# A change to a kernel

A Trainium2 kernel in raw Bass. Each change is traced through the code before it is run; then its result is given, and at the end why.

## The inputs

From the reference program:

~~~python
D_MODEL = 1024
BATCH = 1
SEQ = 256
DEPTH = 2
HEAD_DIM = 64
ATT_HEADS = D_MODEL // 128
ATT_WIDTH = ATT_HEADS * HEAD_DIM
DILATED_CONFIGS = ((128, 1), (512, 4), (2048, 16))
BLOCK = 128
ROPE_THETA = 10000.0
RWKV_HEAD = 64
RWKV_HEADS = D_MODEL // 128
RWKV_WIDTH = RWKV_HEADS * RWKV_HEAD
DECAY_LORA = 64
AAA_LORA = 64
GATE_LORA = 128
RWKV_COLS = 3 * RWKV_WIDTH + DECAY_LORA + AAA_LORA + GATE_LORA
GMLP_CHUNK = 128
GMLP_GROUPS = 8
GMLP_WIDTH = D_MODEL // 2
GMLP_GROUP_DIM = GMLP_WIDTH // GMLP_GROUPS
N_BRANCH = 3
IN_COLS = 3 * ATT_WIDTH + RWKV_COLS + 2 * GMLP_WIDTH + N_BRANCH * D_MODEL
D_FF = 2816
CONV_WIDTH = 3
RMS_EPS = 1e-6
LN_EPS = 1e-5
GN_EPS = 64e-5
NSA_HEADS = 8
NSA_GROUPS = 2
NSA_HPG = NSA_HEADS // NSA_GROUPS
NSA_DH = 64
CMP_BLOCK = 32
CMP_STRIDE = 16
CMP_HIDDEN = 256
SEL_BLOCK = 64
SEL_TOPN = 16
WINDOW = 512
Q_BLOCK = 64
GLA_HEADS = 4
GLA_DK = 128
GLA_DV = 256
GLA_RANK = 16
GLA_TAU = 16.0
GLA_CHUNK = 64
REL_BUCKETS = 32
EPS = 1e-6
def setup_inputs(seed=0):
    out = dict(first_inputs(seed))
    for name, value in second_inputs(seed + 1).items():
        if name != "x":
            out[name + "_2"] = value
    return out
def setup_inputs(seed=0):
    import zlib
    import numpy as np
    out = dict(_drawn_inputs(seed))
    spreads = {}
    factors = {'rwkv_w_up': 5.965,
     'rwkv_a0': 7.378,
     'rwkv_k_k': 4.948,
     'rwkv_k_a': 3.848,
     'rwkv_gn_w': 6.13,
     'rwkv_gn_b': 8.0,
     'gmlp_ln_g': 8.0,
     'gmlp_ln_b': 44.264,
     'gmlp_b_s': 4.614,
     'ffn_conv_b': 6.586,
     'cmp_pos_k_2': 4.334,
     'gla_a_b_2': 2.988}
    for name, (base, spread) in spreads.items():
        noise = np.random.default_rng([zlib.crc32(name.encode()), seed]).standard_normal(out[name].shape)
        drawn = base * np.exp(spread * noise) if base else spread * noise
        out[name] = __import__('jax').numpy.asarray(drawn.astype(out[name].dtype))
    for name, factor in factors.items():
        out[name] = (out[name] * factor).astype(out[name].dtype)
    return out
~~~

## The kernel

This version passes the check below. Parts that the changes do not touch are left out, as marked.

~~~python
from contextlib import ExitStack, contextmanager
import numpy as np
import concourse.bass as bass
from concourse import mybir
ALU = mybir.AluOpType
ACT = mybir.ActivationFunctionType
AX = mybir.AxisListType
F32 = mybir.dt.float32
F32R = mybir.dt.float32r
P = 128
TOK = 256
NT = TOK // P
D = 1024
KD = D // P
DEPTH = 2
HEADS = 8
DH = 64
WIDTH = HEADS * DH
NB = WIDTH // P
D_FF = 2816
NF = D_FF // P
# ... lines 22 to 28 left out
DECAY = float(np.exp(-0.5))
RMS_EPS, LN_EPS, GN_EPS = 1e-6, 1e-5, 64e-5
NEG = -1e30
SLOTS = 2
# ... lines 33 to 38 stand in the diff
NG = GH * GV // P
CONSTS = ["ident", "blockones", "ones", "strict_up", "incl_up", "strict_lo"] + [f"level{i}" for i in range(6)] + ["lower0", "upper"]
def shape_constants():
    i = np.arange(P)
# ... lines 43 to 62 left out
    tiles = rows.reshape(NT, P, -1).transpose(1, 0, 2)
# ... lines 64 to 67 left out
    onehot = (np.arange(32)[:, None] == bucket[None, ::-1]).astype(np.float32)
# ... lines 69 to 71 left out
        self.sem, self.base = sem, 0
    def at(self, n):
        return self.base + n
class Steps(Signal):
    def __init__(self, sem):
        super().__init__(sem)
        self.moving = 0
# ... lines 79 to 82 left out
    def settle(self, eng):
        eng.wait_ge(self.sem, self.moving + self.base)
# ... lines 85 to 90 left out
    steps.moving = it * per
    yield
    assert steps.base - start == per, (steps.base - start, per)
    steps.moving = 0
# ... lines 95 to 109 left out
class Program:
    def __init__(self, nc, ctx):
        self.nc, self.ctx, self.flags = nc, ctx, {}
        self.chunk = self.group = self.phase = self.chunks = 0
# ... lines 114 to 118 left out
    def sem(self, name):
        return self.ctx.enter_context(self.nc.semaphore(name))
    def sb(self, name, shape, dtype=F32):
        return self.ctx.enter_context(self.nc.sbuf_tensor(name, shape, dtype))
    def flag(self, name):
        if name not in self.flags:
            self.flags[name] = Signal(self.sem(name))
        return self.flags[name]
    def all_flags(self):
        return [self.pe_steps, self.act_steps, self.dve_steps, self.pool_steps] + self.slot_landed + list(self.flags.values())
    def end_layer(self):
# ... lines 130 to 134 left out
        self.chunk = self.group = self.phase = 0
# ... lines 136 to 143 left out
    def _(pe):
        meet(pe)
    @block.scalar
    def _(act):
        meet(act)
    @block.vector
    def _(dve):
        meet(dve)
    @block.gpsimd
    def _(pool):
        meet(pool)
def stream(block, k, weights, n):
    k.chunks = n
    @block.sync
    def _(sp):
        split = k.flag("split_low")
        def one(i, j):
            if not isinstance(i, int) or i >= SLOTS:
                sp.wait_ge(split.sem, i + (1 - SLOTS))
            source = weights[bass.ds(i, 1)].rearrange("a p n -> (a p) n")
            sp.dma_start(k.slots[j % SLOTS][:], source).then_inc(k.slot_landed[j % SLOTS].sem, 16)
        repeat(sp, n, SLOTS, one, peel=SLOTS)
def split_high(act, k, n, parity):
# ... lines 167 to 170 left out
    if not isinstance(n, int) or n >= SLOTS:
        act.wait_ge(k.flag("slot_used").sem, n + (1 - SLOTS))
    k.nc.scalar.activation(k.high[slot][:], k.slots[slot][:], ACT.Copy).then_inc(k.flag("split_high").sem, 1)
def split_low(eng, k, n, parity):
# ... lines 175 to 177 left out
    eng.wait_ge(k.flag("split_high").sem, n + 1)
    eng.tensor_tensor(k.low[slot][:], k.slots[slot][:], k.high[slot][:].bitcast(F32),
                      ALU.subtract).then_inc(k.flag("split_low").sem, 1)
def slot_wait(pe, k, n, parity, shape):
    pe.wait_ge(k.flag("split_low").sem, n + 1)
    view = lambda s: s[:, :].rearrange("p (k n) -> p k n", k=shape)
    return view(k.high[parity % SLOTS]), view(k.low[parity % SLOTS])
def split_product(k, out, lhsT, rhs, start, stop):
    (lh, ll), (rh, rl) = lhsT, rhs
    nc_matmul(k, out, lh, rh, start, False)
    nc_matmul(k, out, lh, rl, False, False)
    return nc_matmul(k, out, ll, rh, False, stop)
# ... lines 190 to 198 left out
def product(block, k, kind, width, groups, ktiles=KD, moving=None, stationary=None,
            act=None, dve=None, dve_per=0, unroll=2, low="vector"):
    per = ktiles // 4 if kind == "token" else 1
    first, group0 = k.chunk, k.group
    used = k.flag("slot_used")
# ... lines 204 to 207 left out
    def _(pe):
        def step(i, j):
            ps = k.pair[(group0 + j) % 2]
            bank_wait(pe, k, i, evac)
            for h in range(per):
                wh, wl = slot_wait(pe, k, i * per + (first + h), first + j * per + h, nk)
                if kind == "token":
                    for kt in range(4):
                        for t in range(NT):
                            last = kt == 3 and h == per - 1
                            ins = split_product(k, ps[:, t, 0:width], stationary(4 * h + kt, t, i),
                                                (wh[:, kt, :], wl[:, kt, :]), kt == 0 and h == 0, last)
                else:
                    for b in range(width // P):
                        for kt in range(8):
                            cols = slice(b * P, (b + 1) * P)
                            ins = split_product(k, ps[:, 0, b * TOK:(b + 1) * TOK], (wh[:, kt, cols], wl[:, kt, cols]),
                                                moving(kt), kt == 0, kt == 7)
                ins.then_inc(used.sem, 1)
        repeat(pe, groups, unroll, step, peel=peel)
    def program(eng, fn, s, split, st, per_steps):
        def read_out(i, j):
            eng.wait_ge(used.sem, i * per + (first + per))
            fn(i, j, k.pair[(group0 + j) % 2]).then_inc(s.sem, 1)
# ... lines 232 to 242 left out
    def _(eng):
        program(eng, act, k.flag("act_evac"), split_high, None, 0)
    @block.vector
    def _(eng):
        if dve or low == "vector":
            program(eng, dve, k.flag("dve_evac"), split_low if low == "vector" else None, k.dve_steps, dve_per)
    @block.gpsimd
    def _(eng):
        if low == "gpsimd":
            program(eng, None, None, split_low, None, 0)
    k.chunk += per * groups
    k.group += groups
def nc_matmul(k, out, lhsT, rhs, start, stop):
    return k.nc.tensor.matmul(out, lhsT, rhs, start=start, stop=stop)
# ... lines 257 to 261 left out
def ffn(block, k, add, conv=None):
    first, group0, n = k.chunk, k.group, NF // 2
    assert n % 2 == 1
    used, hidden = k.flag("slot_used"), k.flag("hidden_ready")
    act_evac, dve_evac = k.flag("act_evac"), k.flag("dve_evac")
# ... lines 267 to 272 left out
    def _(pe):
# ... lines 274 to 276 left out
        def down(i, j, parity):
            pe.wait_ge(hidden.sem, i + hidden.at(1))
            n_ = i * 3 + (first + 4) if not (isinstance(i, int) and i == n - 1) else first + 3 * n - 1
            wh, wl = slot_wait(pe, k, n_, parity, 2)
            for kk in range(2):
                for t in range(NT):
                    tok = slice(kk * TOK + t * P, kk * TOK + (t + 1) * P)
                    hh, hl = k.hid_high[:, j % 2, tok], k.hid_low[:, j % 2, tok]
                    for half in range(2):
                        cols = slice(half * 512, (half + 1) * 512)
# ... lines 287 to 289 left out
            ins.then_inc(used.sem, 1)
        def step(i, j):
            ps = k.pair[(group0 + j) % 2]
            if not isinstance(i, int) or i >= 2:
                pe.wait_ge(hidden.sem, i + hidden.at(-1))
            for h in range(2):
                wh, wl = slot_wait(pe, k, a_at(i) + h, a_at(j) + h, 8)
                for b in range(2):
                    for kt in range(8):
                        cols = slice(b * P, (b + 1) * P)
                        ins = split_product(k, ps[:, h, b * TOK:(b + 1) * TOK], (wh[:, kt, cols], wl[:, kt, cols]),
                                            k.h_parts(kt), kt == 0, kt == 7)
                ins.then_inc(used.sem, 1)
# ... lines 303 to 307 left out
    def _(act):
        def step(i, j):
# ... lines 310 to 316 left out
            else:
                act.wait_ge(used.sem, a_at(i) + 1)
                if not isinstance(i, int) or i >= 2:
                    act.wait_ge(hidden.sem, i + hidden.at(-1))
                nc.scalar.activation(y, k.pair[(group0 + j) % 2][:, 0, :], ACT.Silu).then_inc(activated.sem, 1)
# ... lines 322 to 324 left out
    def _(dve):
        def step(i, j):
            ps = k.pair[(group0 + j) % 2]
# ... lines 328 to 360 left out
        for half in range(2):
# ... lines 362 to 367 left out
def turn(block, k, src, ntiles, dst=None):
# ... lines 369 to 374 left out
    bank = lambda n: k.bank[4 + n][:, :].rearrange("p (b t) -> p b t", b=4)
# ... lines 376 to 380 left out
                ins = nc.tensor.transpose(k.bank[4 + n][:, i * P:(i + 1) * P], src[:, t, c:c + P], k.c("ident"))
# ... lines 382 to 403 left out
def operand(block, k, src, half, free):
    high, low, used = k.flag("operand_high"), k.flag("operand_low"), k.flag("slot_used")
    part = lambda x: x[:, 4 * half:4 * half + 4, :]
    @block.scalar
    def _(act):
        act.wait_ge(used.sem, free)
        k.nc.scalar.copy(part(k.h_high), src).then_inc(high.sem, 1)
    @block.vector
    def _(dve):
        dve.wait_ge(high.sem, high.at(1))
        k.nc.vector.tensor_tensor(part(k.h_low), src, part(k.h_high).bitcast(F32), ALU.subtract).then_inc(low.sem, 1)
    @block.tensor
    def _(pe):
        pe.wait_ge(low.sem, low.at(1))
    high.base += 1
    low.base += 1
def rms_norm(block, k, gain, shift=None, eps=RMS_EPS):
# ... lines 421 to 448 left out
        self.tile, self.size, self.at = tile, size, 0
# ... lines 450 to 468 left out
    S = a.take(HEADS, NT, TOK)
# ... lines 470 to 476 left out
        src = qkv[:, t, 0:2 * WIDTH].rearrange("p (h x d) -> p x h d", h=16, x=2)
        dst = rot[:, t, :].rearrange("p (h x d) -> p x h d", h=16, x=2)
# ... lines 479 to 487 left out
    def _(dve):
        rotate(nc.vector.tensor_tensor, k.dve_steps, dve, 0)
    @block.gpsimd
    def _(pool):
        rotate(nc.gpsimd.tensor_tensor, k.pool_steps, pool, 1)
# ... lines 493 to 504 left out
    def out(act, b):
        act.wait_ge(mixed.sem, mixed.at(2 * b + 2))
        nc.scalar.copy(yT[:, b, :], k.bank[4 + b % 2][:, 0:TOK]).then_inc(yread.sem, 1)
# ... lines 508 to 582 left out
    a.at = mark
# ... lines 584 to 590 left out
                ins = nc.tensor.transpose(k.bank[4 + t][:, b * P:(b + 1) * P], src[:, b, t * P:(t + 1) * P], k.c("ident"))
            ins.then_inc(turned.sem, 1)
    @block.scalar
    def _(act):
        for t in range(NT):
            act.wait_ge(turned.sem, turned.at(t + 1))
            nc.scalar.copy(dst[:, t, :], k.bank[4 + t][:, :]).then_inc(read.sem, 1)
# ... lines 598 to 708 left out
            v.tensor_tensor(wide8(Z), wide8(Z), over("ident"), ALU.add)
            v.tensor_tensor(wide8(X), wide8(X), over("ident"), ALU.add).then_inc(masked.sem, 1)
# ... lines 711 to 769 left out
    AR, BT, KT, g, bonus, Btok, Ktok, Vtok, y, S, W, U, ends = keep
    T2, T3, T4, small = scratch
# ... lines 772 to 782 left out
    def _(pool):
        nc.gpsimd.tensor_tensor(diff[:, 0:7, 1:TOK], zT[:, 0:7, 0:TOK - 1], zT[:, 0:7, 1:TOK], ALU.subtract)
        nc.gpsimd.tensor_scalar(diff[:, 0:7, 0:1], zT[:, 0:7, 0:1], -1.0, None, ALU.mult)
    @block.vector
    def _(dve):
        v.tensor_tensor(diff[:, 7:NZ, 1:TOK], zT[:, 7:NZ, 0:TOK - 1], zT[:, 7:NZ, 1:TOK], ALU.subtract)
        v.tensor_scalar(diff[:, 7:NZ, 0:1], zT[:, 7:NZ, 0:1], -1.0, None, ALU.mult)
    phase_end(block, k)
    @block.vector
    def _(dve):
        for b in list(range(12, NZ)) + list(range(12)):
            v.scalar_tensor_tensor(zT[:, b, :], diff[:, b, :], k.col["mu"][:, b:b + 1], zT[:, b, :], ALU.mult, ALU.add)
    phase_end(block, k)
    @block.scalar
    def _(act):
        nc.scalar.activation(th[0:64, :], zT[0:64, 12, :], ACT.Tanh)
        nc.scalar.activation(sgx, zT[:, 13, :], ACT.Sigmoid)
# ... lines 800 to 811 left out
    def _(act):
        nc.scalar.activation(T0f, big[0], ACT.Sigmoid)
        for b in range(NB):
            nc.scalar.activation(T1[:, b, :], four(1)[:, b, :], ACT.Sigmoid, bias=blk("a0", b))
    @block.vector
    def _(dve):
        v.tensor_copy(g, big[2])
        for b in range(NB):
            steps.did(v.tensor_scalar(T5[:, b, :], K[:, b, :], blk("k_k", b), None, ALU.mult))
# ... lines 821 to 837 left out
    def _(pe):
        for half in range(2):
            nc_matmul(k, big[2][:, half * 512:(half + 1) * 512], k.c("blockones"),
                      diff[:, 2 * half:2 * half + 2, :].rearrange("p b t -> p (b t)"), True, True)
    @block.scalar
    def _(act):
        nc.scalar.activation(T2, four(0), ACT.Exp, scale=-DECAY)
        nc.scalar.activation(T3, four(0), ACT.Exp, scale=DECAY)
        nc.scalar.activation(T4, four(1), ACT.Exp, scale=-DECAY)
    @block.vector
    def _(dve):
        steps.did(v.tensor_tensor(T0, R, K, ALU.mult))
        steps.settle(dve)
        for b in range(NB):
            v.tensor_scalar(T0[:, b, :], T0[:, b, :], blk("r_k", b), None, ALU.mult)
    phase_end(block, k)
    @block.tensor
    def _(pe):
        for half in range(2):
            nc_matmul(k, big[3][:, half * 512:(half + 1) * 512], k.c("blockones"), T0f[:, half * 512:(half + 1) * 512],
                      True, True)
    @block.scalar
    def _(act):
        nc.scalar.activation(diff[:, 4:8, :], four(2), ACT.Sqrt)
    @block.gpsimd
    def _(pool):
        nc.gpsimd.tensor_copy(ends, T2[:, :, CHUNK - 1:TOK:CHUNK])
        nc.gpsimd.tensor_tensor(AR[:, :, 1, :], R, T2, ALU.mult)
        nc.gpsimd.tensor_tensor(KT, K, T3, ALU.mult)
# ... lines 867 to 881 left out
    for src, dst in ((BT, Btok), (KT, Ktok), (V, Vtok)):
        turn_back(block, k, src, dst)
    @block.vector
    def _(dve):
        v.memset(S[:, 0], 0.0)
# ... lines 887 to 891 left out
        def _(pe):
            for half in range(2):
                nc_matmul(k, big[0][:, half * 512:(half + 1) * 512], k.c("blockones"), x[:, half * 512:(half + 1) * 512],
                          True, True)
# ... lines 896 to 898 left out
    def _(dve):
        steps.did(v.scalar_tensor_tensor(y, big[0], -1.0 / DH, y, ALU.mult, ALU.add))
        steps.settle(dve)
        v.tensor_tensor(T0f, y, y, ALU.mult)
# ... lines 903 to 905 left out
    def _(dve):
        v.tensor_scalar(T0f, big[0], 1.0 / DH, GN_EPS, ALU.mult, ALU.add)
    phase_end(block, k)
    @block.scalar
    def _(act):
        nc.scalar.activation(T0f, T0f, ACT.Sqrt)
# ... lines 912 to 933 left out
    def _(pool):
        nc.gpsimd.tensor_tensor(w_s.rearrange("p (g i) -> p g i", g=HEADS), w_s.rearrange("p (g i) -> p g i", g=HEADS),
                                k.c("upper").unsqueeze(1).to_broadcast([P, HEADS, P]), ALU.mult)
# ... lines 937 to 947 left out
    def _(act):
        for t in range(NT):
            nc.scalar.activation(k.xn[:, t, 0:WIDTH], vv(t), ACT.Square, accum_out=k.stat[:, t:t + 1])
    phase_end(block, k)
    @block.vector
    def _(dve):
        v.tensor_scalar(k.stat[:, 2:4], k.stat[:, 0:2], 1.0 / WIDTH, LN_EPS, ALU.mult, ALU.add)
    phase_end(block, k)
    @block.scalar
    def _(act):
        nc.scalar.activation(k.stat[:, 4:6], k.stat[:, 2:4], ACT.Sqrt)
# ... lines 959 to 987 left out
    def tiles(m):
        return m.reshape(-1, P, m.shape[1]).transpose(1, 0, 2).reshape(P, SLOT)
    def token(m, kt=4):
# ... lines 991 to 998 left out
    token, channel, ffn = chunk_arrays()
# ... lines 1000 to 1009 left out
    cols = [col(v["c"][0]), col(v["rwkv_mu"][l]), col(v["rwkv_a0"][l]), col(v["rwkv_k_k"][l]), col(v["rwkv_k_a"][l]),
            col(v["rwkv_r_k"][l].reshape(-1)), col(v["rwkv_gn_w"][l]), col(v["rwkv_gn_b"][l]),
            col(v["ffn_conv_w"][l].reshape(-1)), col(v["ffn_conv_b"][l]), v["gmlp_b_s"][l].T]
# ... lines 1013 to 1015 left out
    spread = [v["norm_mix"][l], v["norm_ffn"][l], v["gmlp_ln_g"][l], v["gmlp_ln_b"][l]]
    return [np.concatenate(cols, 1), np.concatenate(wide, 1), np.concatenate(rows), np.concatenate(spread)]
def columns(tile, sizes):
    out, at = {}, 0
# ... lines 1020 to 1026 left out
    used, summed, copied, c_ready = k.flag("ada_used"), k.flag("ada_summed"), k.flag("ada_copied"), k.flag("c_ready")
    groups = 3
    both = lambda g: [k.big[2 * (g % 2) + half] for half in range(2)]
# ... lines 1030 to 1052 left out
        pe.wait_ge(k.flag("small_landed").sem, k.flag("small_landed").base)
# ... lines 1054 to 1076 left out
def first_layer(block, k, A, l):
    nc = k.nc
    a = k.arena
    a.at = 0
# ... lines 1081 to 1083 left out
    small = k.flag("small_landed")
    rowb = a.take(6 * D)
    cact, spread = a.take(KD), a.take(2 * D)
    parts = lambda kt, t: (k.h_high[:, kt, t * P:(t + 1) * P], k.h_low[:, kt, t * P:(t + 1) * P])
    tok = lambda kt, t, i: parts(kt, t)
    row = lambda name: A[name][bass.ds(l, 1)]
# ... lines 1090 to 1093 left out
        for dst, src in ((rowb[0:1, :], row("rows1")[:, 0:6 * D]), (k.w0[0:1, :], row("rows1")[:, 6 * D:6 * D + WIDTH]),
                         (spread, row("spread1")[:, 0:2 * D].partition_broadcast(P).rearrange("p a n -> p (a n)"))):
# ... lines 1096 to 1103 left out
    def _(act):
        split_high(act, k, 0, 0)
# ... lines 1106 to 1117 left out
    a.at = body
# ... lines 1119 to 1125 left out
    a.at = body
# ... lines 1127 to 1132 left out
    S, W, U, ends = a.take(2, NB, 64), a.take(WIDTH), a.take(WIDTH), a.take(NB, NCH)
# ... lines 1134 to 1139 left out
    def _(act):
        act.dma_start(lora, row("wide1")[:, :, 0:2 * WIDTH].rearrange("a p n -> (a p) n")).then_inc(small.sem, 16)
# ... lines 1142 to 1145 left out
    def _(pe):
        pe.wait_ge(small.sem, small.base)
    phase_end(block, k)
    rwkv(block, k, zT, lora, scratch, (AR, BT, KT, g, bonus, Btok, Ktok, Vtok, y, S, W, U, ends), yT[:, NB:2 * NB, :])
    a.at = body
# ... lines 1151 to 1153 left out
    def _(act):
        act.dma_start(k.ln, row("spread1")[:, 2 * D:2 * D + 2 * WIDTH].partition_broadcast(P).rearrange("p a n -> p (a n)")
                      ).then_inc(small.sem, 16)
        act.dma_start(w_s, row("wide1")[:, :, 2 * WIDTH:].rearrange("a p n -> (a p) n")).then_inc(small.sem, 16)
        act.wait_ge(small.sem, small.base + 32)
    small.base += 32
    both = token_out_dyn
# ... lines 1161 to 1164 left out
    a.at = body
    gates = a.take(NT, 3 * D)
# ... lines 1167 to 1183 left out
    def _(dve):
        merge(nc.vector.tensor_tensor, k.dve_steps, dve, 0)
    @block.gpsimd
    def _(pool):
        merge(nc.gpsimd.tensor_tensor, k.pool_steps, pool, 1)
# ... lines 1189 to 1196 left out
    a.at = body
# ... lines 1198 to 1201 left out
def gated_add(k, i, ps, gate):
    cols = slice(i * 512, (i + 1) * 512)
# ... lines 1204 to 1207 left out
        ins = k.nc.vector.tensor_tensor(k.x[:, t, cols], k.x[:, t, cols], k.xn[:, t, cols], ALU.add)
# ... lines 1209 to 1211 left out
def second_stream(v, l):
    token, channel, ffn = chunk_arrays()
    w = v["w_in_2"][l]
    out = ffn(v["ffn1_w_gate_2"][l], v["ffn1_w_up_2"][l], v["ffn1_w_down_2"][l])
    out += channel(w[:, :S_GA]) + token(v["cmp_k_w1_2"][l], 8) + token(v["cmp_v_w1_2"][l], 8)
    out += channel(w[:, S_QB:S_VB]) + token(w[:, S_VB:S_AL]) + token(w[:, S_RB:])
# ... lines 1218 to 1317 stand in the diff
    def _(dve):
        for n, name in enumerate(("pos_k", "pos_v")):
            for g in range(2):
                tokens = pairs[:, n, g, :].rearrange("p (c q) -> p q c", q=8)
# ... lines 1322 to 1327 left out
    parts = [x[:, :, :].rearrange("p a n -> p (a n)")[:, 0:size] for x in (k.hid_high, k.hid_low)]
    bh, bl = (x.rearrange("p (n q c) -> p n q c", n=2, q=16) for x in parts)
    @block.scalar
    def _(act):
        nc.scalar.copy(parts[0], whole)
    phase_end(block, k)
    @block.vector
    def _(dve):
        v.tensor_tensor(parts[1], whole, parts[0].bitcast(F32), ALU.subtract)
    phase_end(block, k)
    @block.tensor
    def _(pe):
        for n in range(2):
# ... lines 1341 to 1351 stand in the diff
        for c in range(first + 1, first + 5):
            split_high(act, k, c, c)
    @block.vector
    def _(dve):
        for c in range(first + 1, first + 5):
            split_low(dve, k, c, c)
    k.chunk += 4
    phase_end(block, k)
# ... lines 1360 to 1367 stand in the diff
        for hb in range(2):
            nc_matmul(k, k.bank[4][0:64, 0:2 * NC], k.col2["w2_k"][:, hb * DH:(hb + 1) * DH], hid[:, 0, hb, :], hb == 0, hb == 1)
        for g in range(2):
            for hb in range(2):
# ... lines 1372 to 1375 left out
    def _(dve):
        for half in range(2):
            v.tensor_copy(keysT[half * 64:half * 64 + 64, 0:2 * NC], k.bank[4][0:64, 0:2 * NC])
        v.tensor_copy(values[0:NC, :], k.bank[5][0:NC, 0:2 * DH])
    phase_end(block, k)
    a.at = mark
def nsa(block, k, qT, keysT, valuesT, kc, vc, gates, oT):
# ... lines 1383 to 1385 left out
    S = a.take(HEADS, NT, 2 * TOK)
# ... lines 1387 to 1395 left out
    def _(pe):
        for u, (h, t) in enumerate(units):
# ... lines 1398 to 1400 left out
            q = qT[p0:p0 + 64, h // 2, t * P:(t + 1) * P]
            for b in range(2):
                nc_matmul(k, k.bank[4 + u % 2][:, b * TOK:b * TOK + n], q, keysT[b][p0:p0 + 64, g, 0:n], True, True)
            nc_matmul(k, k.bank[6 + u % 2][:, 0:NC], q, kc[p0:p0 + 64, g * NC:(g + 1) * NC], True,
# ... lines 1405 to 1410 stand in the diff
                n = (t + 1) * P
                dve.wait_ge(scored.sem, scored.at(u + 1))
                v.tensor_tensor(SS(h, t), k.bank[4 + u % 2][:, :].rearrange("p (b s) -> p b s", b=2)[:, :, 0:n],
                                k.bias[:, h, t, 0:n].unsqueeze(1).to_broadcast([P, 2, n]), ALU.add).then_inc(took.sem, 1)
                v.tensor_tensor(C[:, h, t, 0:NC], k.bank[6 + u % 2][:, 0:NC], k.bias[:, h, t, 31:TOK:16],
                                ALU.add).then_inc(took.sem, 1)
            if u >= 1:
# ... lines 1418 to 1420 left out
                v.tensor_reduce(mx[:, t, h, 0:1], C[:, h, t, 0:NC], AX.X, ALU.max, negate=True).then_inc(maxed.sem, 1)
# ... lines 1422 to 1433 left out
    def _(dve):
        k.dve_steps.did(v.reciprocal(k.rec[:, 0:48], k.tot[:, 0:48]))
        k.dve_steps.settle(dve)
        v.tensor_tensor(k.rec[:, 0:48], k.rec[:, 0:48], gates, ALU.mult)
# ... lines 1438 to 1441 left out
    base = lambda h: 4 * (h % 2)
    def mix(pe, h):
# ... lines 1444 to 1453 left out
        nc_matmul(k, o, vc[0:NC, g], CT[0:NC, h % 2, :], False, True).then_inc(mixed.sem, 1)
# ... lines 1455 to 1467 left out
                ins = nc.tensor.transpose(k.bank[base(h) + 2][0:NC, t * P:(t + 1) * P], C[:, h, t, 0:NC], k.c("ident"))
# ... lines 1469 to 1472 left out
    def out(act, b):
        act.wait_ge(mixed.sem, mixed.at(2 * b + 2))
        nc.scalar.copy(oT[:, b, :], k.bank[3 + 4 * (b % 2)][:, 0:TOK]).then_inc(yread.sem, 1)
    @block.scalar
    def _(act):
# ... lines 1478 to 1482 left out
        for h in range(HEADS):
# ... lines 1484 to 1488 left out
            nc.scalar.copy(PT[:, h % 2, 0, :], k.bank[base(h)][:, 0:384]).then_inc(pread[0].sem, 1)
# ... lines 1490 to 1493 left out
    def _(dve):
# ... lines 1495 to 1501 left out
        for h in range(HEADS):
# ... lines 1503 to 1508 left out
            v.tensor_copy(CT[0:NC, h % 2, :], k.bank[base(h) + 2][0:NC, 0:TOK]).then_inc(pread[1].sem, 1)
# ... lines 1510 to 1512 left out
    a.at = mark
# ... lines 1514 to 1523 left out
    S, ends = a.take(2, GH, GV), a.take(GH, NCH)
# ... lines 1525 to 1539 left out
        nc.scalar.activation(ex, ex, ACT.Ln, bias=1.0)
    phase_end(block, k)
    @block.vector
    def _(dve):
        v.scalar_tensor_tensor(la, big[0], 0.0, ex, ALU.min, ALU.subtract)
# ... lines 1545 to 1553 left out
    def _(dve):
        v.tensor_copy(B, flat4(big[0]))
    phase_end(block, k)
    @block.vector
    def _(dve):
        last = chunks(B)[:, :, :, CHUNK - 1:CHUNK]
        for h in range(GH):
            v.tensor_tensor(chunks(ks)[:, h], last[:, h].to_broadcast([P, NCH, CHUNK]), chunks(B)[:, h], ALU.subtract)
    @block.scalar
    def _(act):
        nc.scalar.activation(qd, flat4(big[0]), ACT.Exp, scale=1.0 / 16)
        nc.scalar.activation(ki, flat4(big[0]), ACT.Exp, scale=-1.0 / 16)
        nc.scalar.activation(ends, B[:, :, CHUNK - 1:TOK:CHUNK], ACT.Exp, scale=1.0 / 16)
    phase_end(block, k)
    @block.scalar
    def _(act):
        nc.scalar.activation(ks, ks, ACT.Exp, scale=1.0 / 16)
    @block.vector
    def _(dve):
        v.tensor_tensor(qd, qd, qT, ALU.mult)
        v.tensor_tensor(ki, ki, kT, ALU.mult)
    phase_end(block, k)
    @block.vector
    def _(dve):
        v.tensor_tensor(ks, ks, kT, ALU.mult)
        v.memset(S[:, 0], 0.0)
    @block.tensor
    def _(pe):
        for n in range(NT * GH):
            h, t = n % GH, slice((n // GH) * P, (n // GH + 1) * P)
            nc_matmul(k, big[1][:, n * P:(n + 1) * P], ki[:, h, t], qd[:, h, t], True, True)
    phase_end(block, k)
    @block.vector
    def _(dve):
        v.tensor_tensor(AT, big[1].rearrange("p (n t) -> p n t", t=P),
                        k.c("incl_up").unsqueeze(1).to_broadcast([P, NT * GH, P]), ALU.mult)
# ... lines 1590 to 1604 left out
        def _(dve):
            for h in range(GH):
                v.scalar_tensor_tensor(nxt[:, h, :], now[:, h, :], ends[:, h, c:c + 1],
                                       big[1][:, h * GV:(h + 1) * GV], ALU.mult, ALU.add)
        @block.scalar
        def _(act):
            nc.scalar.copy(o[rows, t, :], big[0][rows, :])
# ... lines 1612 to 1621 left out
    def _(dve):
        v.tensor_scalar(k.tot[:, 0:8], ss, 1.0 / GV, RMS_EPS, ALU.mult, ALU.add)
    phase_end(block, k)
    @block.scalar
    def _(act):
        nc.scalar.activation(k.rec[:, 0:8], k.tot[:, 0:8], ACT.Sqrt)
# ... lines 1628 to 1643 left out
    a.at = mark
def second_layer(block, k, A, l):
    nc = k.nc
    a = k.arena
    a.at = HEADS * NT * TOK
    small = k.flag("small_landed")
    row = lambda name: A[name][bass.ds(l, 1)]
    tok = lambda kt, t, i: parts(kt, t)
    cols = a.take(sum(SECOND_COLS.values()))
    k.col2 = columns(cols, SECOND_COLS)
    out_norm, k.a_w2 = a.take(D), a.take(WIDTH)
    body = a.at
    gain_landed = k.flag("gain_landed")
    parts = lambda kt, t: (k.h_high[:, kt, t * P:(t + 1) * P], k.h_low[:, kt, t * P:(t + 1) * P])
    stream(block, k, A["stream2"][bass.ds(l, 1)].rearrange("a c p n -> (a c) p n"), 105)
# ... lines 1659 to 1680 stand in the diff
            def _(act):
                act.dma_start(k.spread[:], row("spread2")[:, (n + 1) * D:(n + 2) * D].partition_broadcast(P).rearrange(
                    "p a n -> p (a n)")).then_inc(gain_landed.sem, 16)
# ... lines 1684 to 1689 stand in the diff
        ffn(block, k, lambda dve, half, ps: scaled_add(k, half, ps, 0.5))
        phase_end(block, k)
    feed_forward(0)
    a.at = body
# ... lines 1694 to 1704 stand in the diff
                                                      scale=DH ** -0.5))
    def split_pairs(i, j, ps):
        for n in range(2):
            for g in range(2):
                for par in range(2):
                    ins = nc.scalar.copy(pairs[par * 64:par * 64 + 64, n, g, :],
# ... lines 1711 to 1735 stand in the diff
    qb, kb, vb, rb = a.take(GH, TOK), a.take(GH, TOK), a.take(NT, GH * GV), a.take(NT, GH * GV)
    for dst, scale in ((qb, P ** -0.5), (kb, 1.0)):
        product(block, k, "channel", 256, 2, moving=k.h_parts, unroll=4,
# ... lines 1739 to 1746 left out
    a.at = mixers
# ... lines 1748 to 1760 left out
    def _(dve):
        nc.vector.tensor_tensor(gm[:, 0, 0:D], gm[:, 0, 0:D], gm[:, 0, D:2 * D], ALU.add)
    @block.gpsimd
    def _(pool):
        nc.gpsimd.tensor_tensor(gm[:, 1, 0:D], gm[:, 1, 0:D], gm[:, 1, D:2 * D], ALU.add)
# ... lines 1766 to 1773 left out
    def out(i, j, ps):
        for t in range(NT):
            ins = op(dst[:, t, bass.ds(i * 512, 512)], ps[:, t, :])
        return ins
    return out
def scaled_add(k, i, ps, factor):
    cols = slice(i * 512, (i + 1) * 512)
    for t in range(NT):
        ins = k.nc.vector.scalar_tensor_tensor(k.x[:, t, cols], ps[:, t, :], factor, k.x[:, t, cols], ALU.mult, ALU.add)
    return ins
def build(nc, A, O, dump=None):
    with ExitStack() as ctx:
# ... lines 1786 to 1793 left out
        k.hid_high, k.hid_low = k.sb("hid_high", [P, 2, 512], F32R), k.sb("hid_low", [P, 2, 512], F32R)
        k.high = [k.sb(f"high{i}", [P, SLOT], F32R) for i in range(SLOTS)]
        k.low = [k.sb(f"low{i}", [P, SLOT], F32R) for i in range(SLOTS)]
        k.h_parts = lambda kt: (k.h_high[:, kt, :], k.h_low[:, kt, :])
# ... lines 1798 to 1801 left out
        k.w0, k.spread = k.sb("w0", [1, WIDTH]), k.sb("spread", [P, D])
        k.arena = Arena(k.sb("arena", [P, 25200]), 25200)
        k.xn = k.sb("xn", [P, NT, D])
        banks = [ctx.enter_context(nc.psum_tensor(f"pair{i}", [P, 2, 512], F32)) for i in range(4)]
        k.pair, k.acc = banks[0:2], banks[2:4]
        k.big = [b[:].rearrange("p a n -> p (a n)") for b in banks]
# ... lines 1808 to 1826 stand in the diff
                             ).then_inc(small.sem, 16)
            @block.vector
            def _(dve):
                dve.wait_ge(small.sem, 16)
# ... lines 1831 to 1842 stand in the diff
                second_layer(block, k, A, l)
            k.end_layer()
        stored = ctx.enter_context(nc.semaphore("stored"))
        with nc.Block() as block:
            final_norm(block, "final_norm_2")
            @block.sync
            def _(sp):
                sp.wait_ge(k.flag("phase_arrived").sem, 4 * k.phase)
                sp.dma_start(O["out"].rearrange("a (t p) n -> p (a t) n", p=P), k.xn[:]).then_inc(stored, 16)
                sp.wait_ge(stored, 16)
def host_arrays(v):
# ... lines 1854 to 1860 stand in the diff
    out["stream2"] = f(np.stack([second_stream(v, l) for l in range(DEPTH)]))
    for name, parts in zip(("cols2", "a_w2", "rows2", "spread2"), zip(*[second_small(v, l) for l in range(DEPTH)])):
        out[name] = f(np.stack(parts))
# ... lines 1864 to 1869 left out
def kernel(**inputs):
# ... lines 1871 to 1874 left out
    A = {n[3:]: nc.dram_tensor(n, a.shape, mybir.dt.from_np(a.dtype), kind="ExternalInput").ap() for n, a in arrays.items()}
# ... lines 1876 to 1878 left out
~~~

## The check

Each version is built for the chip and then run in the instruction-level simulator with its race detector on. The run must end, and the outputs must be finite and agree with the reference within bounds. A version can fail by a data race, a semaphore race, a deadlock, NaN or inf, wrong values, a read of memory that it has not written, or a refusal by the build. The simulator fills memory that was never written with NaN and refuses most reads of bytes that still belong to an earlier tile. The race detector takes semaphore waits and drains, with what follows from them, as order. Queue order serves between TensorE's matmuls and transposes, except in the row-tile case below; on another engine it does not order a compute instruction's write after an earlier compute instruction's read, whatever the distance. It also counts as data races, when nothing orders them, two engines on one PSUM bank and 32-partition quadrant, reads included; two matmuls from different row tiles of one tiling mode into one bank and quadrant; and two Pool instructions in which different Q7 cores both read or both write the same 16 partitions, the cores being counted from each operand's start partition. A wait on an engine's compute instruction covers its earlier compute instructions. Most reads of SBUF or PSUM bytes last written under another tensor's name are refused, padding included.

## Change 1, to the kernel above

~~~diff
--- before.py
+++ after.py
@@ -33,6 +33,7 @@
 ADA_SLOTS = 3
 SLOT = 2048
 NC = 15
+GATE_AT, SMALL = 32, 56
 S_KV, S_GA, S_QB = 512, 1280, 1304
 S_KB, S_VB, S_AL, S_RB, S_GM = 1816, 2328, 3352, 3368, 4392
 GH, GV = 4, 256
@@ -1218,100 +1219,64 @@
     out += token(v["w_branch_nsa_2"][l]) + token(v["w_branch_gla_2"][l]) + token(v["w_out_2"][l])
     out += ffn(v["ffn2_w_gate_2"][l], v["ffn2_w_up_2"][l], v["ffn2_w_down_2"][l])
     return np.stack(out)
-SECOND_COLS = {"pos_k": 16, "pos_v": 16, "w_small": KD * 40, "w2_k": 2 * DH, "w2_v": 2 * DH}
+SECOND_COLS = {"pos_k": 16, "pos_v": 16, "w_small": KD * SMALL, "w2_k": 2 * DH, "w2_v": 2 * DH}
 def second_small(v, l):
     pos = lambda p: p.reshape(16, 2, DH).transpose(1, 2, 0).reshape(P, 16)
     tiles = lambda m: m.reshape(-1, P, m.shape[1]).transpose(1, 0, 2).reshape(P, -1)
     w = v["w_in_2"][l]
     cols = [pos(v["cmp_pos_k_2"][l]), pos(v["cmp_pos_v_2"][l]),
-            tiles(np.concatenate([w[:, S_GA:S_QB], w[:, S_AL:S_RB]], 1)), tiles(v["cmp_k_w2_2"][l]),
+            tiles(np.concatenate([w[:, S_AL:S_RB], np.zeros((D, GATE_AT - 16), np.float32), w[:, S_GA:S_QB]], 1)), tiles(v["cmp_k_w2_2"][l]),
             tiles(v["cmp_v_w2_2"][l])]
     rows = [v["gla_a_b_2"][l]]
     spread = [v["ffn1_norm_2"][l], v["mix_norm_2"][l], v["ffn2_norm_2"][l], v["gla_out_norm_2"][l]]
     return [np.concatenate(cols, 1), v["gla_a_w2_2"][l], np.concatenate(rows), np.concatenate(spread)]
-def distance_bias(block, k, A, nc):
+def distance_lines(block, k, A, nc):
     a = k.arena
     a.at = 0
-    k.bias = a.take(HEADS, NT, TOK)
     table, onehot, cols, line = a.take(HEADS), a.take(TOK), a.take(HEADS, P), a.take(HEADS, 512)
-    loaded, v = k.flag("small_landed"), nc.vector
-    pitch = HEADS * 512
+    loaded, v = k.flag("table_landed"), nc.vector
+    @block.vector
+    def _(dve):
+        dve.wait_ge(loaded.sem, 32)
+        for h in range(HEADS):
+            v.tensor_scalar(cols[0:32, h, :], k.c("ones")[0:32, :], table[0:32, h:h + 1], None, ALU.mult)
+        v.memset(line[:, :, TOK:512], NEG)
+    phase_end(block, k)
+    @block.tensor
+    def _(pe):
+        for h in range(HEADS):
+            nc_matmul(k, k.bank[h][:, 0:TOK], cols[0:32, h, :], onehot[0:32, :], True, True)
+    phase_end(block, k)
+    @block.vector
+    def _(dve):
+        for h in range(HEADS):
+            v.tensor_copy(line[:, h, 0:TOK], k.bank[h][:, 0:TOK])
+    phase_end(block, k)
     @block.sync
     def _(sp):
         sp.dma_start(table[0:32, :], A["rel_table"]).then_inc(loaded.sem, 16)
         sp.dma_start(onehot[0:32, :], A["c_onehot"]).then_inc(loaded.sem, 16)
-    @block.vector
-    def _(dve):
-        dve.wait_ge(loaded.sem, loaded.at(32))
-        for h in range(HEADS):
-            v.tensor_scalar(cols[0:32, h, :], k.c("ones")[0:32, :], table[0:32, h:h + 1], None, ALU.mult)
-        v.memset(line[:, :, TOK:512], NEG)
-    phase_end(block, k)
-    @block.tensor
-    def _(pe):
-        for h in range(HEADS):
-            nc_matmul(k, k.bank[h][:, 0:TOK], cols[0:32, h, :], onehot[0:32, :], True, True)
-    phase_end(block, k)
-    @block.vector
-    def _(dve):
-        for h in range(HEADS):
-            v.tensor_copy(line[:, h, 0:TOK], k.bank[h][:, 0:TOK])
-    phase_end(block, k)
-    @block.sync
-    def _(sp):
-        flat = k.lines.rearrange("(p n) -> p n", n=pitch)
+        flat = k.lines.rearrange("(p n) -> p n", n=HEADS * 512)
         sp.wait_ge(k.flag("phase_arrived").sem, 4 * k.phase)
         sp.dma_start(flat[0:P, :].rearrange("p (h n) -> p h n", h=HEADS), line).then_inc(loaded.sem, 16)
-        sp.wait_ge(loaded.sem, loaded.at(48))
+        sp.wait_ge(loaded.sem, 48)
+def distance_bias(block, k):
+    k.arena.at = 0
+    k.bias = k.arena.take(HEADS, NT, TOK)
+    pitch = HEADS * 512
+    @block.scalar
+    def _(act):
         for t in range(NT):
             c = TOK - 1 - t * P
             skewed = k.lines[c:c + P * (pitch - 1)].rearrange("(p n) -> p n", n=pitch - 1)
             for h in range(HEADS):
-                sp.dma_start(k.bias[:, h, t, :], skewed[:, h * 512:h * 512 + TOK]).then_inc(loaded.sem, 16)
-        sp.wait_ge(loaded.sem, loaded.at(48 + 16 * NT * HEADS))
-    loaded.base += 48 + 16 * NT * HEADS
-def keys_values(block, k, keys, values):
-    first, group0 = k.chunk, k.group
-    nc = k.nc
-    used, act_evac, dve_evac = k.flag("slot_used"), k.flag("act_evac"), k.flag("dve_evac")
-    ps = k.pair[group0 % 2]
-    @block.tensor
-    def _(pe):
-        for s in (act_evac, dve_evac):
-            if s.base > 0:
-                pe.wait_ge(s.sem, s.base)
-        wh, wl = slot_wait(pe, k, first, first, 8)
-        for kt in range(8):
-            split_product(k, ps[:, 0, 0:TOK], (wh[:, kt, 0:P], wl[:, kt, 0:P]), k.h_parts(kt), kt == 0, kt == 7)
-        for t in range(NT):
-            for kt in range(8):
-                x = tuple(h[:, t * P:(t + 1) * P] for h in k.h_parts(kt))
-                ins = split_product(k, ps[:, 1, t * P:(t + 1) * P], x, (wh[:, kt, P:2 * P], wl[:, kt, P:2 * P]),
-                                    kt == 0, kt == 7)
-        ins.then_inc(used.sem, 1)
-    @block.scalar
-    def _(act):
-        split_high(act, k, first + 1, first + 1)
-        act.wait_ge(used.sem, first + 1)
-        for g in range(2):
-            for half in range(2):
-                ins = nc.scalar.copy(keys[half * 64:half * 64 + 64, g, :], ps[g * 64:g * 64 + 64, 0, 0:TOK])
-        ins.then_inc(act_evac.sem, 1)
-    @block.vector
-    def _(dve):
-        split_low(dve, k, first + 1, first + 1)
-        dve.wait_ge(used.sem, first + 1)
-        nc.vector.tensor_copy(values, ps[:, 1, 0:TOK].rearrange("p (t n) -> p t n", t=NT)).then_inc(dve_evac.sem, 1)
-    act_evac.base += 1
-    dve_evac.base += 1
-    k.chunk += 1
-    k.group += 1
+                act.dma_start(k.bias[:, h, t, :], skewed[:, h * 512:h * 512 + TOK]).then_inc(k.bias_landed, 16)
 def compress(block, k, pairs, keysT, values):
     nc, v = k.nc, k.nc.vector
     a = k.arena
     mark = a.at
     blocks = a.take(2, 16, 2, NC)
-    hid = a.take(2, 2, 2 * NC)
+    hid, hid_tok = a.take(2, 2, 2 * NC), a.take(2, 2 * P)
     first = k.chunk
     used = k.flag("slot_used")
     @block.vector
@@ -1341,11 +1306,10 @@
             for h in range(2):
                 c = first + 2 * n + h
                 wh, wl = slot_wait(pe, k, c, c, 8)
-                for hb in range(2):
-                    for kt in range(8):
-                        cols, q = slice(hb * P, (hb + 1) * P), 8 * h + kt
-                        ins = split_product(k, k.bank[4 + 2 * n + hb][:, 0:2 * NC], (wh[:, kt, cols], wl[:, kt, cols]),
-                                            (bh[:, n, q, :], bl[:, n, q, :]), q == 0, q == 15)
+                for kt in range(8):
+                    q = 8 * h + kt
+                    ins = split_product(k, k.bank[4 + n][0:2 * NC, 0:2 * P], (bh[:, n, q, :], bl[:, n, q, :]),
+                                        (wh[:, kt, :], wl[:, kt, :]), q == 0, q == 15)
                 ins.then_inc(used.sem, 1)
     @block.scalar
     def _(act):
@@ -1360,8 +1324,19 @@
     @block.scalar
     def _(act):
         for n in range(2):
+            nc.scalar.activation(hid_tok[0:2 * NC, n, :], k.bank[4 + n][0:2 * NC, 0:2 * P], ACT.Silu)
+    phase_end(block, k)
+    @block.tensor
+    def _(pe):
+        for n in range(2):
             for hb in range(2):
-                nc.scalar.activation(hid[:, n, hb, :], k.bank[4 + 2 * n + hb][:, 0:2 * NC], ACT.Silu)
+                at = (2 * n + hb) * 2 * NC
+                nc.tensor.transpose(k.bank[7][:, at:at + 2 * NC], hid_tok[0:2 * NC, n, hb * P:(hb + 1) * P],
+                                    k.c("ident")[0:2 * NC, 0:2 * NC])
+    phase_end(block, k)
+    @block.vector
+    def _(dve):
+        v.tensor_copy(hid.rearrange("p n b c -> p (n b c)"), k.bank[7][:, 0:8 * NC])
     phase_end(block, k)
     @block.tensor
     def _(pe):
@@ -1405,6 +1380,7 @@
                       True).then_inc(scored.sem, 1)
     @block.vector
     def _(dve):
+        dve.wait_ge(k.bias_landed, 16 * NT * HEADS)
         for u in range(len(units) + 1):
             if u < len(units):
                 h, t = units[u]
@@ -1659,22 +1635,16 @@
     @block.scalar
     def _(act):
         spread = row("spread2").partition_broadcast(P).rearrange("p a n -> p (a n)")
-        for dst, src in ((k.spread[:], spread[:, 0:D]), (cols, row("cols2").rearrange("a p n -> (a p) n")),
+        act.dma_start(k.spread[:], spread[:, 0:D]).then_inc(gain_landed.sem, 16)
+        for dst, src in ((cols, row("cols2").rearrange("a p n -> (a p) n")),
                          (k.a_w2[0:16, :], row("a_w2").rearrange("a p n -> (a p) n")), (k.w0[0:1, :], row("rows2")),
                          (out_norm, spread[:, 3 * D:4 * D])):
             act.dma_start(dst, src).then_inc(small.sem, 16)
-        split_high(act, k, 0, 0)
-        act.wait_ge(small.sem, 80)
-    @block.vector
-    def _(dve):
-        split_low(dve, k, 0, 0)
-    small.base += 80
-    phase_end(block, k)
+    small.base += 64
     def norm(n):
         @block.vector
         def _(dve):
-            if n:
-                dve.wait_ge(gain_landed.sem, 16 * n)
+            dve.wait_ge(gain_landed.sem, 16 * (n + 1))
         rms_norm(block, k, k.spread[:])
         if n < 2:
             @block.scalar
@@ -1684,6 +1654,13 @@
     def feed_forward(n):
         a.at = body
         norm(n)
+        if n == 0:
+            @block.scalar
+            def _(act):
+                split_high(act, k, 0, 0)
+            @block.vector
+            def _(dve):
+                split_low(dve, k, 0, 0)
         turn(block, k, k.xn, KD)
         phase_end(block, k)
         k.ffn_act = a.take(2, 512)
@@ -1694,11 +1671,22 @@
     oT, obT = a.take(NB, TOK), a.take(NG, TOK)
     alT = a.take(TOK)
     mixers = a.at
+    small_high, small_low = (x[:, :, :].rearrange("p a n -> p (a n)")[:, 0:KD * SMALL].rearrange("p (k n) -> p k n", k=KD)
+                             for x in (k.hid_high, k.hid_low))
+    w_small = k.col2["w_small"].rearrange("p (k n) -> p k n", k=KD)
+    @block.scalar
+    def _(act):
+        act.wait_ge(small.sem, small.at(0))
+        nc.scalar.copy(small_high, w_small)
     norm(1)
+    @block.vector
+    def _(dve):
+        nc.vector.tensor_tensor(small_low, w_small, small_high.bitcast(F32), ALU.subtract)
     turn(block, k, k.xn, KD)
     phase_end(block, k)
     qT, pairs, keys, values = a.take(NB, TOK), a.take(2, 2, P), a.take(2, 2, TOK), a.take(2, NT, P)
     gates, kc, vc = a.take(NT * 24), a.take(32), a.take(2 * DH)
+    valuesT, gatesT = a.take(2, TOK), a.take(TOK)
     flat = lambda x: x.rearrange("p b t -> p (b t)")
     product(block, k, "channel", 256, 2, moving=k.h_parts, unroll=4,
             act=lambda i, j, ps: nc.scalar.activation(flat(qT[:, 2 * i:2 * i + 2, :]), ps[:, 0, :], ACT.Copy,
@@ -1711,25 +1699,45 @@
                                          ps[g * 64:g * 64 + 64, 0, n * TOK + par:(n + 1) * TOK:2])
         return ins
     product(block, k, "channel", 256, 1, moving=k.h_parts, act=split_pairs)
+    def both_halves(dst):
+        def out(i, j, ps):
+            for g in range(2):
+                for half in range(2):
+                    ins = nc.scalar.copy(dst[half * 64:half * 64 + 64, g, :], ps[g * 64:g * 64 + 64, 0, 0:TOK])
+            return ins
+        return out
     for n in range(2):
-        keys_values(block, k, keys[:, n], values[:, n])
-    wsm = k.col2["w_small"].rearrange("p (k n) -> p k n", k=KD)
-    @block.tensor
-    def _(pe):
-        for t in range(NT):
-            for kt in range(KD):
-                for n, x in enumerate(parts(kt, t)):
-                    nc_matmul(k, k.bank[4][:, t * 24:(t + 1) * 24], x.bitcast(F32), wsm[:, kt, 0:24], kt + n == 0,
-                              kt == KD - 1 and n == 1)
+        product(block, k, "channel", 256, 1, moving=k.h_parts, act=both_halves(keys[:, n]),
+                dve=lambda i, j, ps, n=n: nc.vector.tensor_copy(valuesT[:, n, :], ps[:, 0, TOK:2 * TOK]))
+    @block.tensor
+    def _(pe):
         for kt in range(KD):
-            for n, x in enumerate(k.h_parts(kt)):
-                nc_matmul(k, k.bank[5][0:16, 0:TOK], wsm[:, kt, 24:40], x.bitcast(F32), kt + n == 0,
-                          kt == KD - 1 and n == 1)
-    phase_end(block, k)
-    @block.scalar
-    def _(act):
-        nc.scalar.activation(gates, k.bank[4][:, 0:48], ACT.Sigmoid)
-        nc.scalar.copy(alT[0:16, :], k.bank[5][0:16, 0:TOK])
+            ins = split_product(k, k.bank[4][0:SMALL, 0:TOK], (small_high[:, kt, :], small_low[:, kt, :]), k.h_parts(kt),
+                                kt == 0, kt == KD - 1)
+    phase_end(block, k)
+    @block.tensor
+    def _(pe):
+        for n in range(2):
+            for t in range(NT):
+                nc.tensor.transpose(k.bank[5][:, (2 * n + t) * P:(2 * n + t + 1) * P], valuesT[:, n, t * P:(t + 1) * P],
+                                    k.c("ident"))
+    @block.scalar
+    def _(act):
+        nc.scalar.activation(gatesT[GATE_AT:SMALL, :], k.bank[4][GATE_AT:SMALL, 0:TOK], ACT.Sigmoid)
+        nc.scalar.copy(alT[0:16, :], k.bank[4][0:16, 0:TOK])
+    phase_end(block, k)
+    @block.tensor
+    def _(pe):
+        for t in range(NT):
+            nc_matmul(k, k.bank[6][:, t * 24:(t + 1) * 24], gatesT[GATE_AT:SMALL, t * P:(t + 1) * P],
+                      k.c("ident")[GATE_AT:SMALL, GATE_AT:SMALL], True, True)
+    @block.scalar
+    def _(act):
+        nc.scalar.copy(values.rearrange("p n t d -> p (n t d)"), k.bank[5])
+    phase_end(block, k)
+    @block.scalar
+    def _(act):
+        nc.scalar.copy(gates, k.bank[6][:, 0:48])
     compress(block, k, pairs, kc, vc)
     nsa(block, k, qT, [keys[:, 0], keys[:, 1]], [values[:, 0], values[:, 1]], kc, vc, gates, oT)
     a.at = mixers
@@ -1808,19 +1816,24 @@
         k.bank = [banks[i // 2][:, i % 2, :] for i in range(8)]
         k.lines = nc.dram_tensor("bias_lines", [(P + 1) * HEADS * 512], F32, kind="Internal").ap()
         loaded = ctx.enter_context(nc.semaphore("consts_loaded"))
+        k.bias_landed = ctx.enter_context(nc.semaphore("bias_landed"))
         with nc.Block() as block:
             @block.sync
             def _(sp):
                 sp.dma_start(square[:], A["c_square"]).then_inc(loaded, 16)
                 sp.dma_start(rows[:], A["c_rows"]).then_inc(loaded, 16)
                 sp.dma_start(k.x[:], A["x"].rearrange("a (t p) n -> p (a t) n", p=P)).then_inc(loaded, 16)
-                sp.wait_ge(loaded, 48)
+            @block.vector
+            def _(dve):
+                dve.wait_ge(loaded, 48)
+            distance_lines(block, k, A, nc)
+        k.end_layer()
         with nc.Fori(0, DEPTH) as l:
             with nc.Block() as block:
                 first_layer(block, k, A, l)
             k.end_layer()
-        small = k.flag("final_norm_landed")
         def final_norm(block, name):
+            small = k.flag("final_norm_landed")
             @block.sync
             def _(sp):
                 sp.dma_start(k.spread[:, 0:D], A[name].partition_broadcast(P).rearrange("p a n -> p (a n)")
@@ -1831,12 +1844,12 @@
             small.base += 16
             rms_norm(block, k, k.spread[:, 0:D])
         with nc.Block() as block:
+            distance_bias(block, k)
             final_norm(block, "norm_final")
             @block.vector
             def _(dve):
                 nc.vector.tensor_copy(k.x[:], k.xn[:])
             phase_end(block, k)
-            distance_bias(block, k, A, nc)
         k.end_layer()
         with nc.Fori(0, DEPTH) as l:
             with nc.Block() as block:
@@ -1854,7 +1867,8 @@
     f = lambda a: np.ascontiguousarray(a)
     out = dict(shape_constants())
     out["x"] = v["x"]
-    out["ada"] = f(v["w_ada"].reshape(DEPTH, KD, P, 3, SLOT).transpose(0, 3, 1, 2, 4)).reshape(DEPTH, 3 * KD, P, SLOT)
+    ada = [v["w_ada"][l].reshape(KD, P, 3, SLOT).transpose(2, 0, 1, 3).reshape(3 * KD, P, SLOT) for l in range(DEPTH)]
+    out["ada"] = f(np.stack(ada))
     out["stream1"] = f(np.stack([first_stream(v, l) for l in range(DEPTH)]))
     for name, parts in zip(("cols1", "wide1", "rows1", "spread1"), zip(*[first_small(v, l) for l in range(DEPTH)])):
         out[name] = f(np.stack(parts))
~~~

### Trace

1. Hunks in order.
   - Constants: `GATE_AT, SMALL = 32, 56`. `w_small` grows from 40 to 56 columns per k-tile: alpha at 0:16, zeros at 16:32, gates at 32:56.
   - `distance_bias` splits. `distance_lines` gets its own first block, with flag `table_landed`, banks 0-7 and arena from 0. The new `distance_bias` issues 16 DMAs from the scalar queue, counted on `k.bias_landed`.
   - `keys_values` is removed.
   - `compress`: output becomes token-major in banks 4 and 5, then goes through `hid_tok`, transposes into bank 7, and a copy to `hid`.
   - `nsa`: vector engine waits for `bias_landed`.
   - `second_layer`: the gain DMA counts on `gain_landed`, the other four on `small`; an opening phase is removed; the split of chunk 0 moves after `norm(0)`.
   - Mixer: `small_high/small_low` live in `hid_high/hid_low`; keys and values come from `product` with an `act` and a `dve` reader; the small projection uses bank 4, transposed values bank 5, gates bank 6.
   - `build`: new block, moved `final_norm` flag. `host_arrays`: `ada` is rebuilt.

2. `distance_lines`. The vector engine waits `loaded` at 48 and `table_landed` at 32, which need all three and both DMAs. The third DMA on `table_landed` follows `phase_arrived` at 4*3 = 12, reached only after the vector engine passed its wait, so it cannot feed the 32. Sync then waits for 48. `line` is written in 0:256 by copies and 256:512 by the memset. Closed.

3. `distance_bias`. Is the last skewed read inside the written DRAM? For c = 255, the last row starts at 255 + 127*4095 = 520320, and its last element lies below 520320 + 3840 = 524160, under 128*4096 = 524288. The DMAs land in arena 0:4096, and `second_layer` starts at `a.at = HEADS * NT * TOK` = 4096. `dve.wait_ge(k.bias_landed, 16 * NT * HEADS)` asks for 256 = 16 DMAs of 16. The semaphore is outside `all_flags`, and the same wait holds in layer 1. The printed reader of `k.bias` is that vector stream.

4. `second_layer` start. Norm 0 waits `gain_landed` at 16, norm 1 at 32, norm 2 at 48. Each later gain DMA is issued after `rms_norm`, whose body is left out. The four small DMAs make 64; `small.base += 64` precedes `act.wait_ge(small.sem, small.at(0))`, so 64 is awaited. Columns, `a_w2`, `w0` and `out_norm` have no printed reader before that. Chunk 0 is split before `turn` and its `phase_end`, ahead of the ffn. No fault appears here.

5. `small_high`. 8*56 = 448 of 1024 elements of `hid_high`. The first ffn ends in `phase_end` before the overwrite. `small_low` on the vector engine reads `small_high` after `norm(1)`; ordering rests on a phase inside the left-out `rms_norm`. The PE use comes after the `phase_end` behind `turn`.

6. Keys and values: which banks do the two readers touch? `k.pair` holds tensors `[P, 2, 512]` fp32, so `ps[:, 0, :]` is 512*4 = 2048 bytes, exactly one bank. In `product`, kind "channel" with width 256 runs b = 0, 1 and writes `ps[:, 0, b * TOK:(b + 1) * TOK]`, which is columns 0:256 and 256:512 of that same bank. The scalar reader takes `ps[g * 64:g * 64 + 64, 0, 0:TOK]` in four copies over partitions 0-63 and 64-127. The vector reader takes `ps[:, 0, TOK:2 * TOK]` over all 128 partitions. Every quadrant of the bank is therefore read by two engines. The removed `keys_values` put values in `ps[:, 1, 0:TOK]`, the other bank of the pair.

7. Does anything order those reads? `read_out` on both engines does `eng.wait_ge(used.sem, i * per + (first + per))`, here `first + 1`, one threshold raised by the matmuls. After it, scalar increments `act_evac` and vector increments `dve_evac`. `bank_wait` makes PE wait on these, not one reader on the other. The remaining link is splitting: vector's `split_low` for the next chunk waits for scalar's `split_high` of that chunk. That would order the reads only if scalar put its read before the `split_high` and vector its read after the `split_low`. The order inside `program` is in left-out lines 232 to 242. The removed `keys_values`, which filled the same place in the pipeline, split chunk `first + 1` before waiting on `used`, on both engines. With that order, both reads follow the splits and start on the same `used` increment.

   The Trainium skill's page on PSUM, the Partial Sum Buffer, says a bank is 2 KiB and that scalar and vector accesses to one bank and quadrant at the same time collide, reads against reads and disjoint columns included. The check counts it likewise. This fires at n = 0 and again at n = 1.

8. Small projection. Bank 4 `[0:56, 0:256]` is a full-K accumulation, started at kt = 0 and stopped at kt = 7. After `phase_end`, scalar reads bank 4 while PE transposes values into bank 5: separate banks. Sigmoid reads partitions 32-55 into `gatesT[32:56]`, the same start. The gates matmul has K = 24 from partition 32 on both operands, and `ident[32:56, 32:56]` is a 24 by 24 identity. Both halves come from one row tile into bank 6, while scalar reads bank 5. Legal and ordered.

9. `compress`. The 30 by 256 output sits in bank 4+n; 8 k-tiles by 2 chunks give q = 0..15. The transposes write 30 columns each at 0, 30, 60 and 90 of bank 7, and the copy takes 120, in the order (n, hb, c) that `hid` has. A `phase_end` separates each stage. Only 30 partitions of `hid_tok` are written, and only those are read.

10. Space: the mixers grow by 128 + 512 + 256 elements at the time of `nsa`, whose full allocation is not printed, so the total cannot be formed. The `ada` stack keeps the order of its axes: (3, KD, P, SLOT) per layer.

11. Weighing. The layouts, counts and new semaphores agree where printed. The fault met first is the values reader sharing a bank with the keys reader: one threshold releases both, and no printed line orders one behind the other. The reservation is the left-out order in `program`. The forecast is a data race, reported as a PSUM bank conflict between the scalar and vector engines in the first keys/values product.

Verdict before the run: it fails with a data race (chance of passing: 10 in 100).

### Result

The version failed with a data race.

~~~text
PsumBankConflict: PSUM bank conflict (core 0): Activation READ(pair1) and the earlier DVE READ(pair1) both use PSUM bank 2, partitions 0-31, and nothing orders them: the earlier instruction is DVE instruction #1145 and engine Activation is only synchronized with DVE instructions through #1143.
Prior Instruction I-7075 : DVE TensorCopy wait:S[slot_used]>=37 out=[dt.float32@arena_set+12976:[[25200, 128], [1, 256]]] in=[dt.float32@pair1_set+256:[[1024, 128], [1, 256]]]  update:S[dve_evac]++1
Current Instruction I-7066 : ACT TensorCopy wait:S[slot_used]>=37 out=[dt.float32@arena_set+11232:[[25200, 64], [1, 256]]] in=[dt.float32@pair1_set:[[1024, 64], [1, 256]]] 
~~~

## Trying a fix

Steps 6 and 7 found it: DVE #1145 reads pair1 columns 256:512 while Activation reads 0:256, both released by slot_used>=37, and Activation is ordered only through DVE #1143. One engine must read the bank, so the scalar reader takes the values too, at both n.

~~~diff
--- before.py
+++ after.py
@@ -1700,14 +1700,13 @@
         return ins
     product(block, k, "channel", 256, 1, moving=k.h_parts, act=split_pairs)
-    def both_halves(dst):
+    def both_halves(dst, vdst):
         def out(i, j, ps):
             for g in range(2):
                 for half in range(2):
                     ins = nc.scalar.copy(dst[half * 64:half * 64 + 64, g, :], ps[g * 64:g * 64 + 64, 0, 0:TOK])
-            return ins
+            return nc.scalar.copy(vdst, ps[:, 0, TOK:2 * TOK])
         return out
     for n in range(2):
-        product(block, k, "channel", 256, 1, moving=k.h_parts, act=both_halves(keys[:, n]),
-                dve=lambda i, j, ps, n=n: nc.vector.tensor_copy(valuesT[:, n, :], ps[:, 0, TOK:2 * TOK]))
+        product(block, k, "channel", 256, 1, moving=k.h_parts, act=both_halves(keys[:, n], valuesT[:, n, :]))
     @block.tensor
     def _(pe):
~~~

All five reads of the bank now sit on the scalar engine, and the last one carries the act_evac increment, so the tensor engine's wait covers them all. The product has the same act-only form as split_pairs, and valuesT still reaches the transposes behind a phase_end. No space is added. The remaining risk is a later fault in the changed compress or nsa stages that this one hid; a pass is likelier than not. Chance of passing: 77 in 100.

The patched version passed the check.

The run confirms that the patched version passes the check; it was not run on a chip. It cures the fault: all five reads stand on the scalar engine for both `n`. "One engine must read the bank" is too strong, since separate banks or an order would serve too. That bank_wait covers the reads is likely, its body being left out. Given up: the vector engine's share of the reads.

## Why change 1 failed

The deciding rule is in the check's text and on the Trainium skill's PSUM page: it goes by bank and 32-partition quadrant, reads included, so disjoint columns do not help. Before the change, `keys_values` put values into `ps[:, 1, 0:TOK]`, the other bank of the pair. On a chip, reads that overlap in time could raise `PSUM_COLLISION` and return wrong data.

The trace in hindsight. Steps 6 and 7 decided it, and they hold. Step 1 is false where it gives `distance_lines` its own first block and `build` a new block: the diff adds the call to the block that was already there, which also issues the constant and `x` loads. The verdict did not rest on it. Step 7 leaned on left-out lines of `program`, arguing from the order in `keys_values`; the failing run's message settles that doubt. The message names one pair of reads; the same conflict in the other of the two `n` trips is likely, but was not shown. Step 5's ordering of `small_low` after `small_high` and step 10's space sum rested on unprinted lines; the patched version leaves both unchanged and passes.

To carry over. When a second engine is given part of a matmul result, work out which PSUM bank and quadrants each reader takes: 512 fp32 columns fill one bank, and accesses by two engines, reads included, that nothing orders must use different banks or quadrants.
